# A change to a kernel

A Trainium2 kernel in raw Bass. Each change is traced through the code before it is run; then its result is given, and at the end why.

## The inputs

From the reference program:

~~~python
D_MODEL = 1024
BATCH = 1
SEQ = 256
DEPTH = 2
HEAD_DIM = 64
MLA_HEADS = 8
MLA_Q_RANK = 192
MLA_KV_RANK = 128
MLA_NOPE = 64
MLA_ROPE = 32
MLA_V = 64
ROPE_THETA = 10000.0
FOX_HEADS = 8
DSA_HEADS = 8
IDX_HEADS = 8
IDX_DIM = 32
DSA_MAX_TOPK = 256
N_BRANCH = 3
BRANCH_WIDTH = MLA_HEADS * MLA_V
D_FF = 2816
CONV_WIDTH = 3
Q_BLOCK = 128
LN_EPS = 1e-5
RMS_EPS = 1e-6
DEEPNORM_ALPHA = (2 * DEPTH) ** 0.25
DEEPNORM_BETA = (8 * DEPTH) ** -0.25
SPLIT_SIZES = (
    MLA_Q_RANK, MLA_KV_RANK, MLA_ROPE,
    FOX_HEADS * HEAD_DIM, FOX_HEADS * HEAD_DIM, FOX_HEADS * HEAD_DIM, FOX_HEADS,
    DSA_HEADS * HEAD_DIM, HEAD_DIM, HEAD_DIM,
    IDX_HEADS * IDX_DIM, IDX_DIM, IDX_HEADS,
    N_BRANCH * D_MODEL,
)
D_IN = sum(SPLIT_SIZES)
kernel_name = 'hybrid_mla_fox_dsa_deepnorm'
_drawn_inputs = setup_inputs
def setup_inputs(seed: int = 0) -> dict:
    key = jax.random.key(seed)
    ks = jax.random.split(key, 20)
    f32 = jnp.float32
    nrm = lambda k, shape, scale: jax.random.normal(k, shape, f32) * scale
    x = nrm(ks[0], (BATCH, SEQ, D_MODEL), 1.0)
    start = jax.random.randint(ks[1], (BATCH, 1), 0, 1024, dtype=jnp.int32)
    positions = start + jnp.arange(SEQ, dtype=jnp.int32)[None, :]
    w_in = nrm(ks[2], (DEPTH, D_MODEL, D_IN), D_MODEL ** -0.5)
    b_gate = nrm(ks[3], (DEPTH, N_BRANCH, D_MODEL), 0.02)
    b_forget = 1.0 + 3.0 * jax.random.uniform(ks[4], (DEPTH, FOX_HEADS), f32)
    mla_q_norm = 1.0 + nrm(ks[5], (DEPTH, MLA_Q_RANK), 0.02)
    mla_kv_norm = 1.0 + nrm(ks[6], (DEPTH, MLA_KV_RANK), 0.02)
    mla_w_uq = nrm(ks[7], (DEPTH, MLA_Q_RANK, MLA_HEADS * (MLA_NOPE + MLA_ROPE)), MLA_Q_RANK ** -0.5)
    mla_w_ukv = nrm(ks[8], (DEPTH, MLA_KV_RANK, MLA_HEADS * (MLA_NOPE + MLA_V)), MLA_KV_RANK ** -0.5)
    w_branch = nrm(ks[9], (DEPTH, N_BRANCH, BRANCH_WIDTH, D_MODEL), DEEPNORM_BETA * BRANCH_WIDTH ** -0.5)
    w_out = nrm(ks[10], (DEPTH, D_MODEL, D_MODEL), DEEPNORM_BETA * D_MODEL ** -0.5)
    ln1_g = 1.0 + nrm(ks[11], (DEPTH, D_MODEL), 0.02)
    ln1_b = nrm(ks[12], (DEPTH, D_MODEL), 0.02)
    ffn_w_up = nrm(ks[13], (DEPTH, D_MODEL, 2 * D_FF), D_MODEL ** -0.5)
    ffn_conv_w = nrm(ks[14], (DEPTH, CONV_WIDTH, D_FF), CONV_WIDTH ** -0.5)
    ffn_conv_b = nrm(ks[15], (DEPTH, D_FF), 0.02)
    ffn_w_down = nrm(ks[16], (DEPTH, D_FF, D_MODEL), DEEPNORM_BETA * D_FF ** -0.5)
    ln2_g = 1.0 + nrm(ks[17], (DEPTH, D_MODEL), 0.02)
    ln2_b = nrm(ks[18], (DEPTH, D_MODEL), 0.02)
    return {'x': x, 'positions': positions, 'w_in': w_in, 'b_gate': b_gate, 'b_forget': b_forget,
            'mla_q_norm': mla_q_norm, 'mla_kv_norm': mla_kv_norm, 'mla_w_uq': mla_w_uq, 'mla_w_ukv': mla_w_ukv,
            'w_branch': w_branch, 'w_out': w_out, 'ln1_g': ln1_g, 'ln1_b': ln1_b,
            'ffn_w_up': ffn_w_up, 'ffn_conv_w': ffn_conv_w, 'ffn_conv_b': ffn_conv_b, 'ffn_w_down': ffn_w_down,
            'ln2_g': ln2_g, 'ln2_b': ln2_b}
def setup_inputs(seed=0):
    import zlib
    import numpy as np
    out = dict(_drawn_inputs(seed))
    spreads = {}
    factors = {'b_gate': 8.0, 'mla_q_norm': 8.0, 'mla_kv_norm': 8.0, 'ffn_conv_b': 8.0}
    for name, (base, spread) in spreads.items():
        noise = np.random.default_rng([zlib.crc32(name.encode()), seed]).standard_normal(out[name].shape)
        drawn = base * np.exp(spread * noise) if base else spread * noise
        out[name] = __import__('jax').numpy.asarray(drawn.astype(out[name].dtype))
    for name, factor in factors.items():
        out[name] = (out[name] * factor).astype(out[name].dtype)
    return out
~~~

## The kernel

This version passes the check below. Parts that the changes do not touch are left out, as marked.

~~~python
from contextlib import ExitStack
import numpy as np
import concourse.bass as bass
from concourse import mybir
F32 = mybir.dt.float32
F32R = mybir.dt.float32r
BF16 = mybir.dt.bfloat16
I32 = mybir.dt.int32
ACT = mybir.ActivationFunctionType
ALU = mybir.AluOpType
AX = mybir.AxisListType
P = 128
T = 256
NT = T // P
DM = 1024
KD = DM // P
H = 8
NB = 3
HD = 64
ROPE = 32
HALF = ROPE // 2
QK = HD + ROPE
QR = 192
KVR = 128
IH, IDIM = 8, 32
# ... lines 26 to 28 left out
DEPTH = 2
# ... lines 30 to 35 left out
TOK_COLS = [(C_CQ, QR + KVR + ROPE), (C_SV, HD), (C_FL, H), (C_IW, IH)]
Z_CQ, Z_CKV, Z_KR = 0, QR, QR + KVR
Z_SV, Z_FL, Z_IW = QR + KVR + ROPE, QR + KVR + ROPE + HD, QR + KVR + ROPE + HD + H
ZW = Z_IW + IH
PANEL = 2048
A_AT, FV_AT, FQ_AT, UQ_AT, FK_AT, KEYS_AT, IQ_AT, UKV_AT, SQ_AT = 0, 2, 4, 6, 7, 9, 10, 11, 12
GATE_AT = 14
BR_AT = GATE_AT + NB * KD // 2
OUT_AT = BR_AT + 2 * NB
UP_AT = OUT_AT + 4
DOWN_AT = UP_AT + FT
DOWN_K = [4, 3, 3, 3, 3, 3, 3]
NP = DOWN_AT + 2 * len(DOWN_K)
NGATED = 4
NHI, NLO = 4, 6
# ... lines 51 to 56 left out
SLOTS = NB * H
# ... lines 58 to 64 stand in the diff
B_TOK = ((0, 1), (2, 3))
# ... lines 66 to 68 left out
B_KV = ((0, 1), (2, 3))
B_CUM = 4
B_BIAS = (4, 5)
B_INDEX = (0, 1, 2, 3)
# ... lines 73 to 79 stand in the diff
FEATURE_NO = {p: sum(n for q, n in FEATURES if q < p) for p, _ in FEATURES}
# ... lines 81 to 87 stand in the diff
    feature_product=7, features_by_act=10, features_by_dve=5,
    latent_squares=1, latent_rms=1, latents_normed=1, latents_turned=1, latents_scaled=1, latents_hi=1, latents_lo=1,
    mla_q_product=1, mla_q_ready=NT, rotations_ready=1, queries_rotated=1, rotated=1, mla_kv_product=3,
# ... lines 91 to 99 stand in the diff
    merged_lo_ready=KD,
# ... lines 101 to 103 left out
def build_program(nc, x, positions, w_in, b_gate, b_forget, q_norm, kv_norm, w_uq, w_ukv, w_branch, w_out,
                  ln1_g, ln1_b, w_up, conv_w, conv_b, w_down, ln2_g, ln2_b, out):
    ctx = ExitStack()
    with ctx:
        def sb(name, shape, dt=F32):
            return ctx.enter_context(nc.sbuf_tensor(name, shape, dt))
        def sem(name):
            return ctx.enter_context(nc.semaphore(name))
# ... lines 112 to 117 stand in the diff
        s_x_hi_ready = sem("x_hi_ready")
        s_x_lo_ready = sem("x_lo_ready")
        s_vectors_turned = sem("vectors_turned")
        s_vectors_ready = sem("vectors_ready")
# ... lines 122 to 149 left out
        s_decay_spread = sem("decay_spread")
# ... lines 151 to 157 stand in the diff
        s_gate_ready = sem("gate_ready")
        s_head_turned = sem("head_turned")
        s_head_ready = sem("head_ready")
# ... lines 161 to 166 stand in the diff
        s_turned_odd_ready = sem("turned_odd_ready")
# ... lines 168 to 185 left out
        s_hidden_hi_ready = sem("hidden_hi_ready")
# ... lines 187 to 192 stand in the diff
        s_keys_copied = ctx.enter_context(nc.semaphore("keys_copied"))
        s_const = ctx.enter_context(nc.semaphore("constants_ready"))
        s_setup = ctx.enter_context(nc.semaphore("setup_steps"))
# ... lines 196 to 201 stand in the diff
            return l > 0 and p in EARLY
        def turn_of(l, p):
            return l * NP + p - sum((m, q) < (l, p) for m in range(1, DEPTH) for q in EARLY)
        def slot_of(l, p, n):
            return n + p - A_AT if is_early(l, p) else turn_of(l, p) % n
# ... lines 207 to 212 left out
        ps = ctx.enter_context(nc.psum_tensor("ps", [P, 8, 512], F32))
# ... lines 214 to 217 left out
        x_tok = sb("x_tok", [P, NT, DM])
        xt_hi = sb("xt_hi", [P, KD, T], F32R)
        xt_lo = sb("xt_lo", [P, KD, T], F32R)
        ident = sb("ident", [P, P])
# ... lines 222 to 224 left out
        dist = sb("dist", [P, NT, T])
        cos = sb("cos_t", [P, NT, HALF])
        sin = sb("sin_t", [P, NT, HALF])
        ang = sb("ang", [P, NT, HALF])
        angc = sb("angc", [P, NT, HALF])
        vecs = sb("vecs", [P, P])
        vec_t = sb("vec_t", [P, P])
        bg2 = sb("bg2", [P, NB * KD])
        bfor = sb("bfor", [P, H])
        eps = sb("eps", [P, 2])
        with ExitStack() as over:
# ... lines 236 to 243 stand in the diff
        V_END = V_KN + 1
        def sized(stack):
            return lambda name, shape, dt=F32: stack.enter_context(nc.sbuf_tensor(name, shape, dt))
        with ExitStack() as att:
            sa = sized(att)
            z1 = sa("z1", [P, NT, ZW])
            gates_early = sa("gates_early", [P, SLOTS // 2, T])
            with ExitStack() as over:
                so = sized(over)
                rel_first = so("rel_first", [P, 4, T])
# ... lines 254 to 305 left out
        with ExitStack() as ffn:
# ... lines 307 to 320 left out
            scratch = sf("scratch", [P, 4])
            with ExitStack() as over:
                early_raw = over.enter_context(nc.sbuf_tensor("early_raw", [P, 2, 4 * ZW], F32))
            early_lo = sf("early_lo", [P, 2, 4 * ZW], F32R)
        with ExitStack() as start:
            ss = sized(start)
            pos_row = ss("pos_row", [P, T], I32)
            pos_col = ss("pos_col", [P, NT], I32)
            pos_f = ss("pos_f", [P, T])
            pos_c = ss("pos_c", [P, NT])
            freq = ss("freq", [P, HALF])
            turns = ss("turns", [P, NT, HALF])
        SPAN = (slice(0, P), slice(P, 3 * P))
        ROUND = 1.5 * 2 ** 23
        TWO_PI = (6.28125, 0.0019340515136718750, float(np.float32(2 * np.pi - 6.28125 - 0.0019340515136718750)))
        PI_BELOW = 3.1415925
# ... lines 337 to 339 left out
        def panel_raw(l, p):
            return early_raw[:, p - A_AT, :] if is_early(l, p) else raw[:, slot_of(l, p, NLO), :]
        def panel_lo(l, p):
            return early_lo[:, p - A_AT, :] if is_early(l, p) else w_lo[:, slot_of(l, p, NLO), :]
        def panel_hi(l, p):
            return early_hi[:, p - A_AT, :] if is_early(l, p) else w_hi[:, slot_of(l, p, NHI), :]
# ... lines 346 to 354 left out
        def even_slot_pair(s, lag):
            i, odd = divmod(s - lag, 2)
            return [i] if not odd and 0 <= i < PAIRS else []
# ... lines 358 to 363 left out
        def keys_values(c, t):
            src = ps[:, B_KV[c][t], :].rearrange("p (h n) -> p h n", n=2 * HD)
            k = k_tok[:, t, 4 * QK * c:4 * QK * (c + 1)].rearrange("p (h n) -> p h n", n=QK)
            v = v_tok[:, t, 4 * HD * c:4 * HD * (c + 1)].rearrange("p (h n) -> p h n", n=HD)
            return k[:, :, 0:HD], src[:, :, 0:HD], v, src[:, :, HD:2 * HD]
        def proj_psum(u):
            return ps[:, B_PROJ[u % len(B_PROJ)], 0:T]
# ... lines 371 to 380 stand in the diff
        def view(flat, k, ncol, k0=0, nk=None):
            nk = k - k0 if nk is None else nk
            return flat[:, 0:k * ncol].rearrange("p (k n) -> p k n", k=k)[:, k0:k0 + nk, :]
        def halves(l, p):
# ... lines 385 to 428 left out
            if p < DOWN_AT:
# ... lines 430 to 435 stand in the diff
                    for i in range(2)]
        def panel_extents(p):
# ... lines 438 to 445 left out
            if p >= DOWN_AT:
                return [(P, slice(0, 512 * DOWN_K[(p - DOWN_AT) % len(DOWN_K)]))]
            return [(P, slice(0, PANEL))]
# ... lines 449 to 469 stand in the diff
        def _(pe):
            def product(dst, a_hi, a_lo, b_hi, b_lo, first, last):
                pe.matmul(dst, a_hi, b_hi, start=first, stop=False)
                pe.matmul(dst, a_hi, b_lo, start=False, stop=False)
                return pe.matmul(dst, a_lo, b_hi, start=False, stop=last)
            def panel(l, p, k, ncol):
                pe.wait_ge(s_weights_lo, at("weights_lo", l, p + 1))
                return view(panel_hi(l, p), k, ncol), view(panel_lo(l, p), k, ncol)
            def token_half(l, p, t, k_of, nk, ncol, lhs, dst, first, last):
                whi, wlo = view(panel_hi(l, p), nk, ncol), view(panel_lo(l, p), nk, ncol)
# ... lines 480 to 484 left out
            def by_token(l, p, k_of, nk, ncol, lhs, banks, first, last):
                pe.wait_ge(s_weights_lo, at("weights_lo", l, p + 1))
                for t in range(NT):
                    yield t, token_half(l, p, t, k_of, nk, ncol, lhs, ps[:, banks[t], 0:ncol], first, last)
            def one_token_first(l, panels, lhs, turn):
                for t in range(NT):
                    for n, (p, c, k_of, nk, first, last) in enumerate(panels):
# ... lines 492 to 498 left out
                        if t == 1:
                            ins.then_inc(s_panel_used, 1)
                        elif last:
                            ins.then_inc(s_residual_product, 1)
            def keep_clock_up(bank, n):
                for _ in range(n):
# ... lines 505 to 514 stand in the diff
                                           ident[:])
# ... lines 516 to 525 stand in the diff
            def token_panel_half(l, t, chunk, half):
                first, ncol = ((A_AT, ZW), (FV_AT, H * HD))[chunk]
                if t == 0:
                    pe.wait_ge(s_weights_lo, at("weights_lo", l, first + half + 1))
                pe.wait_ge(s_x_lo_ready, at("x_lo_ready", l, 2 * t + half + 1))
# ... lines 531 to 646 left out
            def head_operands(l, h):
                if h == 0:
                    pe.wait_ge(s_rotated, at("rotated", l, 1))
                    pe.wait_ge(s_queries_rotated, at("queries_rotated", l, 1))
                    pe.wait_ge(s_features_by_act, at("features_by_act", l, 10))
                else:
                    pe.wait_ge(s_head_ready, at("head_ready", l, h))
                for t in range(NT):
                    pe.transpose(ps[0:QK, B_QK, P * t:P * t + P], q_tok[:, t, QK * h:QK * h + QK], ident[:])
                    ins = pe.transpose(ps[0:QK, B_QK, T + P * t:T + P * t + P], k_tok[:, t, QK * h:QK * h + QK], ident[:])
                ins.then_inc(s_head_turned, 1)
# ... lines 658 to 748 left out
            def turn_up(l, f):
                pe.wait_ge(s_up_tokens_ready, at("up_tokens_ready", l, UP_BY_TOKEN + f + 1))
                for i in range(2):
                    for t in range(NT):
                        ins = pe.transpose(ps[:, B_UP[f % len(B_UP)], T * i + P * t:T * i + P * t + P],
                                           u_tok[:, t, f, P * i:P * i + P], ident[:])
                ins.then_inc(s_up_turned, 1)
# ... lines 756 to 774 stand in the diff
# ... lines 775 to 798 left out
# ... lines 799 to 806 stand in the diff
                        scores(l, i)
                    for i in even_slot_pair(s, LAG_T):
# ... lines 809 to 840 left out
        def _(act):
            def split_hi(l, p):
                if l == DEPTH:
                    return
                act.wait_ge(loaded[slot_of(l, p, NLO)], loaded_count(l, p))
                if used_before(l, p, NHI):
                    act.wait_ge(s_panel_used, used_before(l, p, NHI))
                for n, cols in panel_extents(p):
                    ins = act.activation(panel_hi(l, p)[0:n, cols], panel_raw(l, p)[0:n, cols], ACT.Copy)
                ins.then_inc(s_weights_hi, 1)
# ... lines 851 to 894 left out
            def head_out(l, h):
                act.wait_ge(s_head_turned, at("head_turned", l, h + 1))
                if h >= 2:
                    act.wait_ge(s_scores_ready, at("scores_ready", l, 4 + h // 2))
                act.activation(qks[0:QK, h % 2, :, :], ps[0:QK, B_QK, :].rearrange("p (a t) -> p a t", a=2),
                               ACT.Copy).then_inc(s_head_ready, 1)
# ... lines 901 to 940 left out
            def load_vectors(l):
# ... lines 942 to 950 left out
                ):
                    act.dma_start(dst, src).then_inc(s_vecs, 16)
            def load_norm(l, g, b):
# ... lines 954 to 982 stand in the diff
# ... lines 983 to 1017 left out
                    if p == FV_AT + 1:
                        act.wait_ge(s_forget_logits_ready, at("forget_logits_ready", l, 1))
                        act.activation(fe[:], fe[:], ACT.Exp)
                        act.drain()
                        act.activation(fl[:], fe[:], ACT.Ln, bias=1.0).then_inc(s_forget_logs_ready, 1)
                features_out(l, SQ_AT + 1)
# ... lines 1024 to 1031 stand in the diff
                        softmax_exp(l, i, 0)
# ... lines 1033 to 1045 stand in the diff
                split_hi(l, OUT_AT + 1)
# ... lines 1047 to 1097 left out
                if l < DEPTH - 1:
# ... lines 1099 to 1106 stand in the diff
                dve.wait_ge(s_weights_hi, at("weights_hi", l, p + 1))
                for n, cols in panel_extents(p):
                    ins = dve.tensor_tensor(panel_lo(l, p)[0:n, cols], panel_raw(l, p)[0:n, cols],
                                            panel_hi(l, p)[0:n, cols].bitcast(F32), ALU.subtract)
                ins.then_inc(s_weights_lo, 1)
            def x_lo(l, j, t, half):
                dve.wait_ge(s_x_hi_ready, at("x_hi_ready", l, 4 * j + 2 * t + half + 1))
                dst, src = x_half(t, half)
# ... lines 1115 to 1175 left out
            def rotate_keys(l):
# ... lines 1177 to 1180 left out
                dve.tensor_copy(kt[:, :, :, HD:QK],
                                kr[:, :, None, :].broadcast_to([P, NT, H, ROPE])).then_inc(s_rotated, 1)
            def forget_logits(l):
                dve.drain()
                dve.tensor_tensor(fx[:], z1[:, :, Z_FL:Z_FL + H], bfor[:, None, :].broadcast_to([P, NT, H]), ALU.add)
                dve.drain()
                dve.scalar_tensor_tensor(fe[:], fx[:], -1.0, fx[:], ALU.mult, ALU.min).then_inc(s_forget_logits_ready, 1)
# ... lines 1188 to 1210 stand in the diff
                dve.match_replace(ixw[:, SPAN[t]], top8[:], ixw[:, SPAN[t]], TAKEN)
            def selection(l):
                dve.drain()
                dve.tensor_scalar(selm[:], ixw[:], (LOWEST + TAKEN) / 2, MASKED, ALU.is_gt, ALU.mult)
                dve.drain()
                dve.tensor_tensor(selm[:], selm[:], mask3[:], ALU.add)
            def row_least(l, i):
                b, j = divmod(i, 4)
                dve.wait_ge(s_scores_ready, at("scores_ready", l, i + 1))
                if i >= 2:
# ... lines 1221 to 1228 stand in the diff
                        src, dst = ps[:, B_S[a], SPAN[t]], prob[:, i % 2, a, SPAN[t]]
                        if b == DSA:
                            dve.scalar_tensor_tensor(dst, dist[:, t, 0:P * (t + 1)], 2.0 ** -(8 * (h + 1) / H), src,
                                                     ALU.mult, ALU.add)
                    if b == DSA:
                        dve.drain()
                    for t in range(NT):
                        src, dst = ps[:, B_S[a], SPAN[t]], prob[:, i % 2, a, SPAN[t]]
                        if b == DSA:
                            src = dst
                        if b == FOX:
                            more = decay_first[:, h, :] if t == 0 else decay[:, h, :]
                        else:
                            more = (None, mask3, selm)[b][:, SPAN[t]]
# ... lines 1243 to 1256 stand in the diff
            def outputs_lo(l, i):
                dve.wait_ge(s_outputs_hi_ready, at("outputs_hi_ready", l, i + 1))
                hi, lo = outputs(i)
                dve.tensor_tensor(lo, ps[:, B_O, 0:T], hi.bitcast(F32),
                                  ALU.subtract).then_inc(s_outputs_lo_ready, 1)
            def merge(l, q, tiles=range(4)):
                n, c = divmod(q, 2)
                if q == 0 and 0 in tiles:
                    dve.wait_ge(s_gate_ready, at("gate_ready", l, SLOTS))
                for jj in tiles:
                    u, gate = KD * n + 4 * c + jj, KD * W_BRANCH[n] + 4 * c + jj
                    if jj == 3:
                        dve.wait_ge(s_panel_used, at("panel_used", l, BR_AT + q + 1))
                    else:
                        dve.wait_ge(s_proj_product, at("proj_product", l, 3 * q + jj + 1))
                    if u >= KD + NGATED:
                        dve.wait_ge(s_merged_added, at("merged_added", l, u - KD - NGATED + 1))
                    dst = merged[:, u, :] if n == 0 else gated[:, u % NGATED, :]
                    dve.scalar_tensor_tensor(dst, gate_at(gate), 1.0, proj_psum(u), ALU.add,
                                             ALU.mult).then_inc(s_proj_gated, 1)
# ... lines 1277 to 1319 left out
            def hidden(l, f, buf, first):
# ... lines 1321 to 1323 left out
                dve.tensor_tensor(hf[:, buf, :], ge[:, buf, :], ps[:, B_UP[f % len(B_UP)], T:2 * T], ALU.mult).then_inc(s_hidden_ready, 1)
            def hidden_lo(l, f, buf):
# ... lines 1326 to 1331 stand in the diff
            dve.drain()
# ... lines 1333 to 1373 stand in the diff
                    if p in (FK_AT, FK_AT + 1):
                        fox_keys(l, p)
                    if p == KEYS_AT:
# ... lines 1377 to 1383 stand in the diff
                    if p == 1:
# ... lines 1385 to 1402 left out
                        log_forget(l)
# ... lines 1404 to 1430 stand in the diff
                merged_lo(l, 1)
                split_lo(l, OUT_AT + 1)
# ... lines 1433 to 1484 left out
        def _(pool):
# ... lines 1486 to 1492 left out
            pool.tensor_copy(ident_b[:], ident[:]).then_inc(s_const, 1)
# ... lines 1494 to 1496 left out
                                         pattern=[[-1, P]], channel_multiplier=1)
# ... lines 1498 to 1518 stand in the diff
                        pool.wait_ge(s_merged_added, at("merged_added", l, u - 2 * KD + 1))
                    pool.tensor_tensor(merged[:, u % KD, :], merged[:, u % KD, :], gated[:, u % NGATED, :],
                                       ALU.add).then_inc(s_merged_added, 1)
# ... lines 1522 to 1533 left out
~~~

## The check

Each version is built for the chip and then run in the instruction-level simulator with its race detector on. The run must end, and the outputs must be finite and agree with the reference within bounds. A version can fail by a data race, a semaphore race, a deadlock, NaN or inf, wrong values, a read of memory that it has not written, or a refusal by the build. The simulator fills memory that was never written with NaN and refuses most reads of bytes that still belong to an earlier tile.

## Change 1, to the kernel above

~~~diff
--- before.py
+++ after.py
@@ -58,7 +58,7 @@
 PAIRS = SLOTS // 2
 FOX, MLA, DSA = 0, 1, 2
 W_BRANCH = (1, 0, 2)
-LAG_S, LAG_E, LAG_T, LAG_V = 2, 3, 4, 5
+LAG_S, LAG_E, LAG_T, LAG_V = 1, 2, 3, 4
 LAST_SLOT = 2 * (PAIRS - 1) + LAG_V
 HEAD_ROWS = (HD, QK, HD)
 B_S, B_PT, B_GATE, B_O, B_QK = (0, 1), (2, 3), (4, 5), 6, 7
@@ -73,7 +73,7 @@
 B_PROJ = (4, 5, 7)
 B_R = ((2, 3), (0, 1))
 B_X = ((4, 5), (6, 7))
-B_VEC = 3
+B_VEC = (4, 3)
 B_UP = (6, 7, 4, 5)
 B_UP_TOK = (2, 0, 4)
 FEATURES = ((FQ_AT, 2), (FQ_AT + 1, 2), (FK_AT, 2), (FK_AT + 1, 2), (KEYS_AT, 1), (IQ_AT, 2), (SQ_AT, 2), (SQ_AT + 1, 2))
@@ -81,7 +81,7 @@
 FEATURE_TILES = sum(n for _, n in FEATURES)
 BY_DVE = {FK_AT, FK_AT + 1, KEYS_AT}
 PER = dict(
-    weights_hi=NP, weights_lo=NP, panel_used=NP,
+    weights_hi=NP, weights_lo=NP, panel_used=NP, first_hi=1, first_lo=1,
     x_ready_0=4, x_ready_1=4, x_turned=4 * NT, x_hi_ready=4 * NT, x_lo_ready=4 * NT,
     vectors_turned=1, vectors_ready=1, gate_bias_ready=1,
     tokens_product=2, tokens_even_ready=2, tokens_odd_ready=2,
@@ -91,9 +91,9 @@
     mla_kv_even_ready=2, mla_kv_odd_ready=2,
     forget_logits_ready=1, forget_logs_ready=1, log_forgets_ready=1, decay_product=1, decay_ready=1,
     decay_turned=4, decay_spread=4, decay_masked=1,
-    index_product=NT, index_relu_ready=NT, index_head_added=NT, index_masked=NT, selection_ready=1,
+    index_product=NT, index_relu_ready=NT, index_masked=NT, selection_ready=1,
     gate_product=SLOTS // 2, gate_ready=SLOTS, head_turned=H, head_ready=H,
-    scores_ready=PAIRS, maxima_ready=SLOTS, probs_ready=SLOTS, probs_normed=SLOTS,
+    scores_ready=PAIRS, maxima_ready=SLOTS, probs_ready=SLOTS, sums_inverted=PAIRS, probs_normed=SLOTS,
     probs_turned=SLOTS, turned_even_ready=PAIRS, turned_odd_ready=PAIRS,
     pair_output=PAIRS, outputs_hi_ready=PAIRS, outputs_lo_ready=PAIRS,
     proj_product=NB * KD * 3 // 4, proj_gated=NB * KD, merged_added=(NB - 1) * KD, merged_hi_ready=KD,
@@ -112,6 +112,8 @@
         s_weights_hi = sem("weights_hi")
         s_weights_lo = sem("weights_lo")
         s_panel_used = sem("panel_used")
+        s_first_hi = sem("first_hi")
+        s_first_lo = sem("first_lo")
         s_x_ready_0 = sem("x_ready_0")
         s_x_ready_1 = sem("x_ready_1")
         s_x_turned = sem("x_turned")
@@ -151,7 +153,6 @@
         s_decay_masked = sem("decay_masked")
         s_index_product = sem("index_product")
         s_index_relu_ready = sem("index_relu_ready")
-        s_index_head_added = sem("index_head_added")
         s_index_masked = sem("index_masked")
         s_selection_ready = sem("selection_ready")
         s_gate_product = sem("gate_product")
@@ -161,6 +162,7 @@
         s_scores_ready = sem("scores_ready")
         s_maxima_ready = sem("maxima_ready")
         s_probs_ready = sem("probs_ready")
+        s_sums_inverted = sem("sums_inverted")
         s_probs_normed = sem("probs_normed")
         s_probs_turned = sem("probs_turned")
         s_turned_even_ready = sem("turned_even_ready")
@@ -187,6 +189,7 @@
         s_hidden_lo_ready = sem("hidden_lo_ready")
         loaded = [ctx.enter_context(nc.semaphore(f"w_loaded{i}")) for i in range(NLO + len(EARLY))]
         s_in = ctx.enter_context(nc.semaphore("inputs_loaded"))
+        s_first_in = ctx.enter_context(nc.semaphore("first_half_loaded"))
         s_x_in = [ctx.enter_context(nc.semaphore(f"x_loaded{t}")) for t in range(NT)]
         s_vecs = ctx.enter_context(nc.semaphore("vectors_loaded"))
         s_gb = ctx.enter_context(nc.semaphore("norm_vectors_loaded"))
@@ -196,6 +199,8 @@
         s_out = ctx.enter_context(nc.semaphore("outputs_stored"))
         def at(name, l, count):
             return l * PER[name] + count
+        def normed(l, j, half):
+            return 4 * l + 2 * j + half - 1
         def later(l, p, n):
             return divmod(l * NP + p + n, NP)
         def is_early(l, p):
@@ -236,8 +241,6 @@
             early_hi = over.enter_context(nc.sbuf_tensor("early_hi", [P, 2, PANEL], F32R))
         ot_hi = sb("ot_hi", [P, 8, T], F32R)
         ot_lo = sb("ot_lo", [P, 8, T], F32R)
-        waited = sb("waited", [P, NT + 1])
-        taken = sb("taken", [P, NT + PAIRS])
         V_CW, V_CB, V_BG = 0, 3 * FT, 4 * FT
         V_QN = V_BG + NB * KD
         V_KN = V_QN + 2
@@ -371,10 +374,12 @@
         def feature_psum(p, i):
             return ps[:, B_FEAT[(FEATURE_NO[p] + i) % 2], 0:T]
         inv_freq = (np.float32(THETA) ** (-np.arange(HALF, dtype=np.float32) / np.float32(HALF))).astype(np.float32)
-        def loads(p):
-            return 2 if p != KEYS_AT and p not in (A_AT, A_AT + 1) else 3 if p == KEYS_AT else 2 + len(TOK_COLS) - 1
+        def loads(l, p):
+            if p in (A_AT, A_AT + 1):
+                return len(TOK_COLS) + (1 if (l, p) != (0, 0) else 0)
+            return 3 if p == KEYS_AT else 2
         def loaded_count(l, p):
-            return 16 * sum(loads(g % NP) for g in range(l * NP + p + 1)
+            return 16 * sum(loads(*divmod(g, NP)) for g in range(l * NP + p + 1)
                             if slot_of(*divmod(g, NP), NLO) == slot_of(l, p, NLO))
         def weight_rows(w, l, r0, nr, c0, ncol):
             return w[bass.ds(l, 1), r0:r0 + nr, c0:c0 + ncol].rearrange("a (k p) n -> p (a k) n", p=P)
@@ -430,6 +435,13 @@
                 return up_halves(l, s, p - UP_AT)
             c, g = divmod(p - DOWN_AT, len(DOWN_K))
             return cut(w_down, P * sum(DOWN_K[:g]), DOWN_K[g], 512 * c, 512)
+        def first_panel(half):
+            panel, rows, to = view(panel_raw(0, A_AT), 4, ZW), 256 * half, 0
+            pieces = []
+            for c, n in TOK_COLS:
+                pieces.append((panel[:, 2 * half:2 * half + 2, to:to + n], weight_rows(w_in, 0, rows, 256, c, n)))
+                to += n
+            return pieces
         def up_halves(l, s, f):
             return [(view(s, KD, 2 * P)[:, :, P * i:P * i + P],
                      w_up[bass.ds(l, 1), :, bass.ds(f * P + DFF * i, P)].rearrange("a (k p) n -> p (a k) n", p=P))
@@ -449,21 +461,27 @@
         block = ctx.enter_context(nc.Block())
         @block.sync
         def _(sp):
-            for t in range(NT):
-                sp.dma_start(x_tok[:, t, :], x[0, P * t:P * t + P, :]).then_inc(s_x_in[t], 16)
+            for half in range(2):
+                cols = slice(512 * half, 512 * half + 512)
+                sp.dma_start(x_tok[:, 0, cols], x[0, 0:P, cols]).then_inc(s_x_in[0], 16)
+            for dst, src in first_panel(0)[:2]:
+                sp.dma_start(dst, src).then_inc(s_first_in, 16)
+            for dst, src in first_panel(1):
+                sp.dma_start(dst, src).then_inc(loaded[slot_of(0, 0, NLO)], 16)
+            sp.dma_start(x_tok[:, 1, :], x[0, P:2 * P, :]).then_inc(s_x_in[1], 16)
             for l in range(DEPTH):
                 for p in range(NP):
                     if used_before(l, p, NLO):
                         sp.wait_ge(s_panel_used, used_before(l, p, NLO))
-                    for dst, src in halves(l, p):
+                    for dst, src in halves(l, p) if (l, p) != (0, 0) else []:
                         sp.dma_start(dst, src).then_inc(loaded[slot_of(l, p, NLO)], 16)
             for t in range(NT):
                 for half in range(2):
                     cols = slice(512 * half, 512 * half + 512)
                     if t == 0:
-                        sp.wait_ge(s_x_ready_0, DEPTH * PER["x_ready_0"] + half + 1)
+                        sp.wait_ge(s_x_ready_0, normed(DEPTH, 0, half))
                     else:
-                        sp.wait_ge(s_x_ready_1, DEPTH * PER["x_ready_1"] + half + 1)
+                        sp.wait_ge(s_x_ready_1, normed(DEPTH, 0, half))
                     sp.dma_start(out[0, P * t:P * t + P, cols], x_tok[:, t, cols]).then_inc(s_out, 16)
             sp.wait_ge(s_out, 16 * 2 * NT)
         @block.tensor
@@ -505,10 +523,12 @@
                     pe.matmul(ps[:, bank, 0:P], ident_b[:], ident_b[:], start=True, stop=True)
             def turn_x(l, j, t):
                 for half in range(2):
-                    if t == 0:
-                        pe.wait_ge(s_x_ready_0, at("x_ready_0", l, 2 * j + half + 1))
+                    if l == 0 and j == 0:
+                        pe.wait_ge(s_x_in[t], 16 if t else 16 * (half + 1))
+                    elif t == 0:
+                        pe.wait_ge(s_x_ready_0, normed(l, j, half))
                     else:
-                        pe.wait_ge(s_x_ready_1, at("x_ready_1", l, 2 * j + half + 1))
+                        pe.wait_ge(s_x_ready_1, normed(l, j, half))
                     for k in range(KD // 2):
                         kk = KD // 2 * half + k
                         ins = pe.transpose(ps[:, B_X[t][half], P * k:P * k + P], x_tok[:, t, P * kk:P * kk + P],
@@ -516,10 +536,27 @@
                     ins.then_inc(s_x_turned, 1)
             def turn_vectors(l):
                 pe.wait_ge(s_vecs, 16 * N_VECS * (l + 1))
-                pe.transpose(ps[:, B_VEC, 0:P], vecs[:], ident[:]).then_inc(s_vectors_turned, 1)
+                pe.transpose(ps[:, B_VEC[l], 0:P], vecs[:], ident[:]).then_inc(s_vectors_turned, 1)
+            def first_token_panel():
+                whi, wlo = view(panel_hi(0, A_AT), 4, ZW), view(panel_lo(0, A_AT), 4, ZW)
+                for t in range(NT):
+                    if t == 1:
+                        turn_x(0, 0, 1)
+                    pe.wait_ge(s_x_lo_ready, 2 * t + 1)
+                    for k in range(4):
+                        if t == 0 and k == 0:
+                            pe.wait_ge(s_first_lo, 1)
+                        if t == 0 and k == 2:
+                            pe.wait_ge(s_weights_lo, 1)
+                        tok = slice(P * t, P * t + P)
+                        ins = product(ps[:, B_TOK[0][t], 0:ZW], xt_hi[:, k, tok], xt_lo[:, k, tok], whi[:, k, :], wlo[:, k, :],
+                                      k == 0, False)
+                ins.then_inc(s_panel_used, 1)
             def token_panel(l, chunk, half):
-                at, ncol = ((A_AT, ZW), (FV_AT, H * HD))[chunk]
-                for t, ins in by_token(l, at + half, 4 * half, 4, ncol, (xt_hi, xt_lo), B_TOK[chunk], half == 0, half == 1):
+                if chunk == 0:
+                    pe.wait_ge(s_x_lo_ready, at("x_lo_ready", l, 4))
+                first, ncol = ((A_AT, ZW), (FV_AT, H * HD))[chunk]
+                for t, ins in by_token(l, first + half, 4 * half, 4, ncol, (xt_hi, xt_lo), B_TOK[chunk], half == 0, half == 1):
                     if half == 1 and t == 0:
                         ins.then_inc(s_tokens_product, 1)
                 ins.then_inc(s_panel_used, 1)
@@ -756,19 +793,15 @@
             pe.wait_ge(s_const, N_CONST)
             for l in range(DEPTH):
                 if l == 0:
-                    before = {0: 48, 1: 24}
-                    for t in range(NT):
-                        keep_clock_up(B_X[1][1], before[t])
-                        turn_x(l, 0, t)
-                    keep_clock_up(2, 8)
-                    pe.wait_ge(s_x_lo_ready, at("x_lo_ready", l, 3))
-                    token_panel(l, 0, 0)
+                    keep_clock_up(B_X[1][1], 20)
+                    turn_x(l, 0, 0)
+                    keep_clock_up(B_X[1][1], 24)
+                    first_token_panel()
+                    token_panel(l, 0, 1)
+                    token_panel(l, 1, 0)
                     turn_vectors(l)
-                    pe.wait_ge(s_x_lo_ready, at("x_lo_ready", l, 4))
-                    token_panel(l, 0, 1)
+                    token_panel(l, 1, 1)
                     pe.wait_ge(s_vectors_ready, at("vectors_ready", l, 1))
-                    token_panel(l, 1, 0)
-                    token_panel(l, 1, 1)
                 else:
                     token_panel_half(l, 0, 0, 0)
                     turn_vectors(l)
@@ -799,8 +832,8 @@
                 for s in range(LAST_SLOT + 1):
                     if s < SLOTS:
                         gate_tile(l, s)
-                    if H <= s < 2 * H:
-                        head_operands(l, s - H)
+                    if H - 1 <= s < 2 * H - 1:
+                        head_operands(l, s - H + 1)
                     if SLOTS <= s:
                         branch_panel(l, s - SLOTS, (0, 1))
                     for i in even_slot_pair(s, LAG_S):
@@ -954,29 +987,36 @@
                 one = bass.ds(l, 1)
                 act.dma_start(ln_g[:], g[one].rearrange("a d -> (a d)").partition_broadcast(P)).then_inc(s_gb, 16)
                 act.dma_start(ln_b[:], b[one].rearrange("a d -> (a d)").partition_broadcast(P)).then_inc(s_gb, 16)
+            for dst, src in first_panel(0)[2:]:
+                act.dma_start(dst, src).then_inc(s_first_in, 16)
             act.dma_start(pos_row[:], positions.partition_broadcast(P)).then_inc(s_in, 16)
             act.dma_start(pos_col[:], positions.rearrange("a (t p) -> p (a t)", p=P),
                           allow_slow_non_contiguous=True).then_inc(s_in, 16)
             act.wait_ge(s_setup, 1)
-            act.wait_ge(s_x_in[0], 16)
-            for i in range(2):
-                act.activation(scratch[:, i:i + 1], eps[:, 0:1], ACT.Copy).then_inc(s_x_ready_0, 1)
-            act.wait_ge(s_x_in[1], 16)
-            for i in range(2, 4):
-                act.activation(scratch[:, i:i + 1], eps[:, 0:1], ACT.Copy).then_inc(s_x_ready_1, 1)
+            act.activation(scratch[:, 0:1], eps[:, 0:1], ACT.Copy)
             for l in range(DEPTH):
                 if l == 0:
                     x_hi(l, 0, 0)
-                    split_hi(l, 0)
+                    for half in range(2):
+                        cols = slice(2 * ZW * half, 2 * ZW * half + 2 * ZW)
+                        if half == 0:
+                            act.wait_ge(s_first_in, 16 * len(TOK_COLS))
+                        else:
+                            act.wait_ge(loaded[slot_of(0, 0, NLO)], loaded_count(0, 0))
+                        ins = act.activation(panel_hi(0, 0)[:, cols], panel_raw(0, 0)[:, cols], ACT.Copy)
+                        if half == 0:
+                            ins.then_inc(s_first_hi, 1)
+                        else:
+                            ins.then_inc(s_weights_hi, 1)
                     x_hi(l, 0, 1)
+                    split_hi(l, 1)
                     load_vectors(l)
-                    split_hi(l, 1)
                 for p in range(GATE_AT):
                     if l == 0 or p >= 2:
                         split_hi(*later(l, p, 2))
-                    if p == 0:
+                    if p == (FV_AT if l == 0 else 0):
                         act.wait_ge(s_vectors_turned, at("vectors_turned", l, 1))
-                        act.activation(vec_t[:], ps[:, B_VEC, 0:P], ACT.Copy).then_inc(s_vectors_ready, 1)
+                        act.activation(vec_t[:], ps[:, B_VEC[l], 0:P], ACT.Copy).then_inc(s_vectors_ready, 1)
                     if p in (A_AT + 1, FV_AT + 1):
                         tokens_out(l, p // 2)
                     if p in (FQ_AT, FQ_AT + 1, IQ_AT, SQ_AT):
@@ -1024,8 +1064,6 @@
                 index_relu(l, 1)
                 act.wait_ge(s_gate_bias_ready, at("gate_bias_ready", l, 1))
                 for s in range(LAST_SLOT + 1):
-                    if s % 2 == 0 and s < SLOTS:
-                        split_hi(l, GATE_AT + s // 2 + 2)
                     for i in even_slot_pair(s, LAG_T + 1):
                         probs_odd_out(l, i)
                     for i in even_slot_pair(s, LAG_E):
@@ -1033,13 +1071,16 @@
                         softmax_exp(l, i, 1)
                     for i in even_slot_pair(s, LAG_V + 1):
                         outputs_hi(l, i)
+                    if s % 2 == 1 and s < SLOTS:
+                        split_hi(l, GATE_AT + s // 2 + 2)
                     if s < SLOTS:
                         gate(l, s)
-                    if H <= s < 2 * H:
-                        head_out(l, s - H)
+                    if H - 1 <= s < 2 * H - 1:
+                        head_out(l, s - H + 1)
                     if SLOTS <= s:
                         split_hi(l, BR_AT + s - SLOTS + 2)
                 outputs_hi(l, PAIRS - 1)
+                split_hi(l, BR_AT + 5)
                 split_hi(l, OUT_AT)
                 merged_hi(l, 0)
                 merged_hi(l, 1)
@@ -1099,8 +1140,6 @@
                     x_hi(l + 1, 0, 1)
         @block.vector
         def _(dve):
-            def take_wait(n):
-                dve.memset(taken[:, n:n + 1], 0.0)
             def split_lo(l, p):
                 if l == DEPTH:
                     return
@@ -1188,23 +1227,10 @@
             def log_forget(l):
                 dve.wait_ge(s_forget_logs_ready, at("forget_logs_ready", l, 1))
                 dve.scalar_tensor_tensor(fx[:], fx[:], 0.0, fl[:], ALU.min, ALU.subtract).then_inc(s_log_forgets_ready, 1)
-            def index_scores(l, t):
-                dve.wait_ge(s_index_relu_ready, at("index_relu_ready", l, t + 1))
-                rel, keys = (rel_first, rel_second)[t], P * (t + 1)
-                for h in range(IH):
-                    w = z1[:, t, Z_IW + h:Z_IW + h + 1]
-                    r = rel[:, h % 4, keys * (h // 4):keys * (h // 4) + keys]
-                    if h == 0:
-                        ins = dve.tensor_scalar(ix[:, SPAN[t]], r, w, None, ALU.mult)
-                    else:
-                        dve.drain()
-                        ins = dve.scalar_tensor_tensor(ix[:, SPAN[t]], r, w, ix[:, SPAN[t]], ALU.mult, ALU.add)
-                ins.then_inc(s_index_head_added, 1)
             def take_eight(l, n):
                 t = n // (TOPK // 8)
                 if n % (TOPK // 8) == 0:
                     dve.wait_ge(s_index_masked, at("index_masked", l, t + 1))
-                    take_wait(t)
                 dve.drain()
                 dve.max(top8[:], ixw[:, SPAN[t]])
                 dve.drain()
@@ -1221,8 +1247,6 @@
                     dve.wait_ge(s_probs_turned, at("probs_turned", l, 2 * i - 2))
                 if i == 0:
                     dve.wait_ge(s_decay_masked, at("decay_masked", l, 1))
-                if b != DSA:
-                    take_wait(NT + i)
                 for a in range(2):
                     h = 2 * j + a
                     for t in range(NT):
@@ -1243,14 +1267,9 @@
                         ins = dve.tensor_tensor_reduce(dst, src, more, 1.0, 3.0e38, ALU.add, ALU.min,
                                                        accum_out=least[:, i % 2, a, t:t + 1])
                     ins.then_inc(s_maxima_ready, 1)
-            def normalise(l, i, a):
-                dve.wait_ge(s_probs_ready, at("probs_ready", l, 2 * i + a + 1))
-                dve.reciprocal(rinv[:, i % 2, a, :], rsum[:, i % 2, a, :])
-                dve.drain()
-                for t in range(NT):
-                    p = prob[:, i % 2, a, SPAN[t]]
-                    ins = dve.tensor_scalar(p, p, rinv[:, i % 2, a, t:t + 1], None, ALU.mult)
-                ins.then_inc(s_probs_normed, 1)
+            def invert_sums(l, i):
+                dve.wait_ge(s_probs_ready, at("probs_ready", l, 2 * i + 2))
+                dve.reciprocal(rinv[:, i % 2, :, :], rsum[:, i % 2, :, :]).then_inc(s_sums_inverted, 1)
             def probs_even_out(l, i):
                 dve.wait_ge(s_probs_turned, at("probs_turned", l, 2 * i + 1))
                 dve.tensor_copy(pts[:, 0, :], ps[:, B_PT[0], 0:3 * P]).then_inc(s_turned_even_ready, 1)
@@ -1326,6 +1345,31 @@
                 dve.wait_ge(s_hidden_hi_ready, at("hidden_hi_ready", l, f + 1))
                 dve.tensor_tensor(tile_at(ht_lo, f), hf[:, buf, :], tile_at(ht_hi, f).bitcast(F32),
                                       ALU.subtract).then_inc(s_hidden_lo_ready, 1)
+            def positions_turned():
+                dve.wait_ge(s_in, 32)
+                dve.tensor_copy(pos_f[:], pos_row[:])
+                dve.tensor_copy(pos_c[:], pos_col[:])
+                dve.drain()
+                for t in range(NT):
+                    dve.tensor_scalar(dist[:, t, :], pos_f[:], pos_c[:, t:t + 1], None, ALU.subtract)
+                    dve.tensor_scalar(ang[:, t, :], freq[:], pos_c[:, t:t + 1], None, ALU.mult)
+                dve.drain()
+                dve.scalar_tensor_tensor(dist[:], dist[:], -1.0, dist[:], ALU.mult, ALU.max)
+                dve.tensor_scalar(turns[:], ang[:], 1.0 / (2 * np.pi), ROUND, ALU.mult, ALU.add)
+                dve.drain()
+                dve.tensor_scalar(turns[:], turns[:], -ROUND, None, ALU.add)
+                dve.drain()
+                for part in TWO_PI:
+                    dve.scalar_tensor_tensor(ang[:], turns[:], -part, ang[:], ALU.mult, ALU.add)
+                    dve.drain()
+                dve.tensor_scalar(angc[:], ang[:], np.pi / 2, None, ALU.add)
+                dve.drain()
+                dve.tensor_scalar(turns[:], angc[:], np.pi, -2 * np.pi, ALU.is_gt, ALU.mult)
+                dve.drain()
+                dve.tensor_tensor(angc[:], angc[:], turns[:], ALU.add)
+                dve.drain()
+                dve.tensor_scalar(ang[:], ang[:], PI_BELOW, -PI_BELOW, ALU.min, ALU.max)
+                dve.tensor_scalar(angc[:], angc[:], PI_BELOW, -PI_BELOW, ALU.min, ALU.max).then_inc(s_setup, 1)
             dve.memset(eps[:, 0:1], LN_EPS)
             dve.memset(eps[:, 1:2], RMS_EPS)
             dve.memset(vecs[:], 0.0)
@@ -1333,41 +1377,30 @@
             dve.memset(freq[:, 0:1], float(inv_freq[0])).then_inc(s_setup, 1)
             for j in range(1, HALF):
                 dve.memset(freq[:, j:j + 1], float(inv_freq[j]))
-            dve.wait_ge(s_in, 32)
-            dve.tensor_copy(pos_f[:], pos_row[:])
-            dve.tensor_copy(pos_c[:], pos_col[:])
-            dve.drain()
-            for t in range(NT):
-                dve.tensor_scalar(dist[:, t, :], pos_f[:], pos_c[:, t:t + 1], None, ALU.subtract)
-                dve.tensor_scalar(ang[:, t, :], freq[:], pos_c[:, t:t + 1], None, ALU.mult)
-            dve.drain()
-            dve.scalar_tensor_tensor(dist[:], dist[:], -1.0, dist[:], ALU.mult, ALU.max)
-            dve.tensor_scalar(turns[:], ang[:], 1.0 / (2 * np.pi), ROUND, ALU.mult, ALU.add)
-            dve.drain()
-            dve.tensor_scalar(turns[:], turns[:], -ROUND, None, ALU.add)
-            dve.drain()
-            for part in TWO_PI:
-                dve.scalar_tensor_tensor(ang[:], turns[:], -part, ang[:], ALU.mult, ALU.add)
-                dve.drain()
-            dve.tensor_scalar(angc[:], ang[:], np.pi / 2, None, ALU.add)
-            dve.drain()
-            dve.tensor_scalar(turns[:], angc[:], np.pi, -2 * np.pi, ALU.is_gt, ALU.mult)
-            dve.drain()
-            dve.tensor_tensor(angc[:], angc[:], turns[:], ALU.add)
-            dve.drain()
-            dve.tensor_scalar(ang[:], ang[:], PI_BELOW, -PI_BELOW, ALU.min, ALU.max)
-            dve.tensor_scalar(angc[:], angc[:], PI_BELOW, -PI_BELOW, ALU.min, ALU.max).then_inc(s_setup, 1)
             dve.wait_ge(s_const, N_CONST)
             for l in range(DEPTH):
                 if l == 0:
                     x_lo(l, 0, 0, 0)
                     x_lo(l, 0, 0, 1)
+                    for half in range(2):
+                        cols = slice(2 * ZW * half, 2 * ZW * half + 2 * ZW)
+                        if half == 0:
+                            dve.wait_ge(s_first_hi, 1)
+                        else:
+                            dve.wait_ge(s_weights_hi, 1)
+                        ins = dve.tensor_tensor(panel_lo(0, 0)[:, cols], panel_raw(0, 0)[:, cols],
+                                                panel_hi(0, 0)[:, cols].bitcast(F32), ALU.subtract)
+                        if half == 0:
+                            ins.then_inc(s_first_lo, 1)
+                        else:
+                            ins.then_inc(s_weights_lo, 1)
                     x_lo(l, 0, 1, 0)
-                    split_lo(l, 0)
                     x_lo(l, 0, 1, 1)
                     split_lo(l, 1)
+                    split_lo(l, 2)
+                    positions_turned()
                 for p in range(GATE_AT):
-                    if l == 0 or p >= 2:
+                    if p >= (1 if l == 0 else 2):
                         split_lo(*later(l, p, 2))
                     if p in (A_AT + 1, FV_AT + 1):
                         tokens_out(l, p // 2)
@@ -1377,7 +1410,7 @@
                         shared_keys(l)
                     if p == UQ_AT + 1:
                         rotate_queries(l)
-                    if p == 0:
+                    if p == FV_AT + 1:
                         dve.wait_ge(s_vectors_ready, at("vectors_ready", l, 1))
                         dve.tensor_scalar(bg2[:], vec_t[:, V_BG:V_BG + NB * KD], 0.5, None,
                                           ALU.mult).then_inc(s_gate_bias_ready, 1)
@@ -1404,27 +1437,26 @@
                     if p == FK_AT + 1:
                         rotate_keys(l)
                 for s in range(LAST_SLOT + 1):
-                    if s % 2 == 0 and s < SLOTS:
-                        split_lo(l, GATE_AT + s // 2 + 2)
-                    for i in even_slot_pair(s, LAG_E):
-                        row_least(l, i)
                     for i in even_slot_pair(s, LAG_T + 1):
                         probs_even_out(l, i)
                     for i in even_slot_pair(s, LAG_E):
-                        normalise(l, i, 0)
-                        normalise(l, i, 1)
+                        row_least(l, i)
+                    for i in even_slot_pair(s, LAG_E + 1):
+                        invert_sums(l, i)
                     for i in even_slot_pair(s, LAG_V + 1):
                         outputs_lo(l, i)
-                    if s < NT:
-                        index_scores(l, s)
+                    if SLOTS <= s:
+                        merge(l, s - SLOTS)
+                        split_lo(l, BR_AT + s - SLOTS + 2)
+                    if s % 2 == 1 and s < SLOTS:
+                        split_lo(l, GATE_AT + s // 2 + 2)
                     if 2 <= s < 18:
                         take_eight(l, s - 2)
-                    if s == 18:
+                    if s == 17:
                         selection(l)
-                    if SLOTS <= s:
-                        split_lo(l, BR_AT + s - SLOTS + 2)
-                        merge(l, s - SLOTS)
                 outputs_lo(l, PAIRS - 1)
+                merge(l, 3)
+                split_lo(l, BR_AT + 5)
                 split_lo(l, OUT_AT)
                 merge(l, 4)
                 merged_lo(l, 0)
@@ -1498,21 +1530,37 @@
             ins.then_inc(s_const, 1)
             pool.affine_select(out=tri[:, 0:P], in_=tri[:, 0:P], compare_op=ALU.is_ge, fill=0.0, base=0,
                                pattern=[[1, P]], channel_multiplier=-1).then_inc(s_const, 1)
-            def take_wait(n):
-                pool.tensor_tensor(waited[:, n:n + 1], eps[:, 0:1], eps[:, 0:1], ALU.mult)
             pool.wait_ge(s_const, N_CONST)
             pool.wait_ge(s_setup, 1)
             for l in range(DEPTH):
                 pool.wait_ge(s_decay_spread, at("decay_spread", l, 4))
-                take_wait(NT)
                 causal = dict(compare_op=ALU.is_ge, fill=MASKED, base=0, pattern=[[0, H], [-1, P]], channel_multiplier=1)
                 pool.affine_select(out=decay_first[:], in_=decay[:, :, 0:P], **causal)
                 pool.affine_select(out=decay[:, :, P:T], in_=decay[:, :, P:T], **causal).then_inc(s_decay_masked, 1)
                 for t in range(NT):
-                    pool.wait_ge(s_index_head_added, at("index_head_added", l, t + 1))
-                    take_wait(t)
+                    pool.wait_ge(s_index_relu_ready, at("index_relu_ready", l, t + 1))
+                    rel, keys = (rel_first, rel_second)[t], P * (t + 1)
+                    for h in range(IH):
+                        w = z1[:, t, Z_IW + h:Z_IW + h + 1]
+                        r = rel[:, h % 4, keys * (h // 4):keys * (h // 4) + keys]
+                        if h == 0:
+                            pool.tensor_scalar(ix[:, SPAN[t]], r, w, 1.0, ALU.mult, ALU.mult)
+                        else:
+                            pool.tensor_scalar(r, r, w, 1.0, ALU.mult, ALU.mult)
+                    for h in range(1, IH):
+                        r = rel[:, h % 4, keys * (h // 4):keys * (h // 4) + keys]
+                        pool.drain()
+                        pool.tensor_tensor(ix[:, SPAN[t]], ix[:, SPAN[t]], r, ALU.add)
+                    pool.drain()
                     pool.affine_select(out=ixw[:, SPAN[t]], in_=ix[:, SPAN[t]], compare_op=ALU.is_ge, fill=LOWEST,
                                        base=P * t, pattern=[[-1, P * (t + 1)]], channel_multiplier=1).then_inc(s_index_masked, 1)
+                for i in range(PAIRS):
+                    pool.wait_ge(s_sums_inverted, at("sums_inverted", l, i + 1))
+                    for a in range(2):
+                        for t in range(NT):
+                            p = prob[:, i % 2, a, SPAN[t]]
+                            ins = pool.tensor_scalar(p, p, rinv[:, i % 2, a, t:t + 1], 1.0, ALU.mult, ALU.mult)
+                        ins.then_inc(s_probs_normed, 1)
                 for u in range(KD, NB * KD):
                     pool.wait_ge(s_proj_gated, at("proj_gated", l, u + 1))
                     if u >= 2 * KD:
~~~

### Trace

1. Hunks in diff order.
 - Lags become 1, 2, 3, 4, so `LAST_SLOT` goes from 27 to 26.
 - `B_VEC` becomes (4, 3).
 - `PER` and the semaphores gain `first_hi`, `first_lo` and `sums_inverted`, and lose `index_head_added`. `s_first_in` is added.
 - `normed` is added. `waited` and `taken` are removed.
 - `loads(l, p)` and `first_panel` cut panel (0, 0) into two row halves.
 - SP loads token tile 0 of x as two column halves on `s_x_in[0]`, then panel pieces, then tile 1.
 - PE: new waits in `turn_x`, new `first_token_panel`, new start order, heads one slot earlier.
 - ACT: startup increments removed, panel 0 split by halves, splits moved to odd slots, `split_hi(l, BR_AT + 5)` added.
 - DVE: `index_scores` and `normalise` removed, `invert_sums` added, `positions_turned` moved later, `merge(l, 3)` added.
 - Pool: takes the index sum and the probability scaling.

2. Counts of `s_x_ready_0`. The old wait was 4l+2j+half+1 and ACT gave two startup increments. Those are removed, and `normed` returns 4l+2j+half-1. For l=0, j=1 the waits are 1 and 2. For l=1, j=0 they are 3 and 4. For `DEPTH` they are 7 and 8, against 8 increments in all. Both forms shift by two, so the counts agree.

3. The x load. SP runs, for half 0 and half 1, `sp.dma_start(x_tok[:, 0, cols], x[0, 0:P, cols]).then_inc(s_x_in[0], 16)`. Nothing stands between the two transfers, so both are in flight on one semaphore, which ends at 32. PE runs `pe.wait_ge(s_x_in[t], 16 if t else 16 * (half + 1))`. Half 0 waits for 16 and half 1 for 32.
 Can the value 16 come from anything other than the first transfer? The Trainium skill page on DMA says that a transfer's increments arrive separately from the engines that carry it, and that two transfers in flight sharing one semaphore let a threshold pass before the first has landed. It also says that one queue does not make completion first-in first-out. For example, 9 increments of half 0 and 7 of half 1 give 16. The transposes of k = 0 to 3 would then read unwritten columns of `x_tok[:, 0, 0:512]`. The wait at 32 is whole. The wait at 16 can be met by different increments, and no printed line closes it.

4. Panel (0, 0). `len(TOK_COLS)` is 4. `first_panel(0)` gives two pieces on SP and two on ACT, all on `s_first_in`. ACT waits for 64, the full total, so the mixture there is harmless. `first_panel(1)` gives four to `loaded[0]`, and `loads(0, 0)` is 4, so the wait is 64, again the total. Panel 6, which reuses the raw slot, is held by `used_before`. Columns 0 to 863 are half 0 and 864 to 1727 half 1, matching k = 0, 1 and k = 2, 3 of the view. This closes.

5. `first_token_panel`. At t=0, k=0 it waits `s_first_lo` 1; at k=2 it waits `s_weights_lo` 1. ACT writes both high halves before `x_hi(l, 0, 1)`, and DVE both low halves before `x_lo(l, 0, 1, 0)`, so the turn of tile 1 after t=0 makes no cycle. `s_x_lo_ready` 1 then 3 cover the first halves of the two tiles; `token_panel` waits 4 for the rest. `s_panel_used` rises once for panel 0.

6. `B_VEC[0]` = 4. Token panels (1, 0) and (1, 1) hold banks 2 and 3 around `turn_vectors`, so bank 3 is avoided. Bank 4 held `B_X[0][0]`, and its readers finished before `x_lo_ready` 4, which PE had waited for. Later users of bank 4 are in lines left out.

7. `positions_turned` now runs after `split_lo(l, 2)`. Its `pos_row`, `pos_f` and `turns` belong to `start`, opened after `att` closed, so they share the base where `z1` lies: 2·432·4 = 3456 bytes against about 2.3 KB. ACT's `tokens_out` at p=1 may write `z1`. Is it behind the move? PE's product needs only `weights_lo` 2, which precedes the move. ACT's wait for the second `s_setup` increment is in a left-out line; whether it comes before p=1 cannot be settled. A data race remains possible.

8. Slots. Scores of pair i come at 2i+1, `row_least` at 2i+2, `invert_sums` and the turn at 2i+3, and even output copies and the value product at 2i+4. Pair 4 at slot 9 needs heads 0 and 1, turned at slots 7 and 8. `head_out` of head 2 waits for five scores, which PE issues at slot 9 after head 2's transposes; no cycle. Pair 8's `row_least` at slot 18 follows `selection` at 17. The last `take_eight` is n=15 at s=17, before it.

9. Pool scaling. `invert_sums` waits `probs_ready` 2i+2, then `s_sums_inverted` lets Pool read `rinv[:, i % 2]`. The buffer's reuse at i+2 follows `row_least(i+2)`, which waits `probs_turned` 2i+2, hence after Pool's scaling of pair i. The operands are SBUF tensors with a `[P, 1]` scalar, legal for Pool.

10. Pool index sum. It writes head 0's product to `ix` and scales `rel` in place for heads 1 to 7, then adds seven times with a drain before each. It waits `index_relu_ready`, and DVE waits `index_masked`. `rel_first` lies in an `over` scope that shares space with a later allocation in left-out lines; `row_least(0)` at s=2 runs before `take_eight`'s wait. If `prob` lies there, nothing printed orders it. This stays open.

11. Tail. Slots 24 to 26 cover branch panels 0 to 2. ACT and DVE gain `BR_AT + 5`, and DVE gains `merge(l, 3)`. The splits reach BR+1 at slot 23 and BR+4 at 26, so the sequence is complete. PE's work for panel 3 must come in lines 809 to 840, which are left out; whether they start from `LAST_SLOT` is not visible. `merge(3)` waits on Pool's `merged_added` only after pair 11 is scaled, without a cycle.

12. Weighing. Steps 7, 10 and 11 rest on lines left out. Step 3 is complete on printed lines and is met at the first PE transposes: one semaphore, two unordered transfers, and a wait at an intermediate total. The forecast is a semaphore race on `s_x_in[0]`. Second is a data race on the `start` region against `z1`.

Verdict before the run: it fails with a semaphore race (chance of passing: 27 in 100).

### Result

The version failed with a semaphore race.

~~~text
SemaphoreRace: PE (I-527) waits for semaphore $188 x_loaded0 >= 16, which can be met by SP (I-52) (incremented it to 16) and also by SP (I-53) (incremented it to 32): on hardware the wait may pass after either.
~~~

## Trying a fix

Step 3 found this fault: I-527 is PE's half-0 wait for 16 on `x_loaded0`, and I-52 and I-53 are likely SP's two column-half loads of token tile 0. Each half needs its own semaphore, which keeps the early start that one wait for 32 would lose.

~~~diff
--- before.py
+++ after.py
@@ -192,4 +192,5 @@
         s_first_in = ctx.enter_context(nc.semaphore("first_half_loaded"))
         s_x_in = [ctx.enter_context(nc.semaphore(f"x_loaded{t}")) for t in range(NT)]
+        s_x_first = ctx.enter_context(nc.semaphore("x_first_half_loaded"))
         s_vecs = ctx.enter_context(nc.semaphore("vectors_loaded"))
         s_gb = ctx.enter_context(nc.semaphore("norm_vectors_loaded"))
@@ -464,5 +465,5 @@
             for half in range(2):
                 cols = slice(512 * half, 512 * half + 512)
-                sp.dma_start(x_tok[:, 0, cols], x[0, 0:P, cols]).then_inc(s_x_in[0], 16)
+                sp.dma_start(x_tok[:, 0, cols], x[0, 0:P, cols]).then_inc(s_x_in[0] if half else s_x_first, 16)
             for dst, src in first_panel(0)[:2]:
                 sp.dma_start(dst, src).then_inc(s_first_in, 16)
@@ -525,5 +526,5 @@
                 for half in range(2):
                     if l == 0 and j == 0:
-                        pe.wait_ge(s_x_in[t], 16 if t else 16 * (half + 1))
+                        pe.wait_ge(s_x_in[t] if t or half else s_x_first, 16)
                     elif t == 0:
                         pe.wait_ge(s_x_ready_0, normed(l, j, half))
~~~

Each of the three x semaphores now receives one transfer of 16, and PE waits for that full count before the matching transposes, so no wait can be met by another load. One semaphore is added; the last number printed, $188, leaves room below 256. The main risk is a fault that the first one hid: the `start` region against `z1` from step 7, or `rel_first` against a later allocation from step 10. Both rest on left-out lines. Chance of passing: 66 in 100.

The patched version read memory that it had not written, or went out of bounds.

~~~text
RuntimeError: Attempt to read data for sbuf tensor pos_f (id: 92) accessed memory that's potentially conflicting with
  - z1 (line 250, 
~~~

### A second try, on top of the first

The first fault is gone, and a second one that it hid now shows, the one that step 7 left open. The message is cut after `z1 (line 250,`. It names a read of `pos_f`, which lies in `start`, on the base that `z1` also uses. `positions_turned` reads `pos_f`, but change 1 put it after `split_lo(l, 1)` and `split_lo(l, 2)`. The former raises `weights_lo` to 2, all that PE still needs from DVE's splits for `token_panel(l, 0, 1)` and `tokens_product`; ACT's `tokens_out(l, 0)` then likely writes `z1` while DVE is still at the positions. A repair has to finish all reads in `start` before that increment. Calling `positions_turned` just before `split_lo(l, 1)` does so, needs no space or semaphore, and still leaves it behind x and panel (0, 0).

~~~diff
--- before.py
+++ after.py
@@ -1398,7 +1398,7 @@
                     x_lo(l, 0, 1, 0)
                     x_lo(l, 0, 1, 1)
+                    positions_turned()
                     split_lo(l, 1)
                     split_lo(l, 2)
-                    positions_turned()
                 for p in range(GATE_AT):
                     if p >= (1 if l == 0 else 2):
~~~

DVE now reads everything in `start` before the increment of `weights_lo` to 2, and PE's `tokens_product` needs that count, so the writes of `z1` come later. `positions_turned` waits only for `s_in` at 32, whose two loads ACT issues before its loop, so no cycle arises, and all counts stay. The main risk is the overlay of `rel_first` from step 10, where Pool may still read while `row_least` writes, and the left-out tail of step 11. Chance of passing: 66 in 100.

The patched version passed the check.

The last run confirms that the two patches together pass the check; the patched version was not run on a chip. Both cure their faults: each x transfer has its own semaphore and wait, and the reads of `start` are done before `weights_lo` reaches 2. The second try said that a repair has to finish them before that increment; that is one repair, and a wait ahead of the write of `z1`, or space of its own for `start`, would order or separate them too. What is given up is part of the later placing of `positions_turned`: the low splits of panels 1 and 2 now wait behind it and `s_in`. That ACT's `tokens_out(l, 0)` wrote `z1`, and that it waits for `tokens_product` before it writes, was a guess at left-out lines, so the account of the second cure rests on them.

## Why change 1 failed

The deciding rule comes from the Trainium skill's page on DMA: engines finish independently and each posts its own +1, so where unordered transfers in flight share a semaphore, only a wait for their full total proves that one has landed. The starting kernel had one x transfer on each semaphore of `s_x_in`.

A chip could be harmed too: the skill page reports stale reads from this pattern, and here the transposes of columns 0 to 511 could read bytes not yet landed (not run).

The second fault has its own rule: buffers that share bytes need every use of those bytes by the earlier one ordered before the first write to them by the later one. In the starting kernel DVE did all the position work before its loop, so before any `weights_lo` increment that the token products wait for.

The trace in hindsight. The forecast was right. Step 3 decided it, with the totals 16 and 32 and the mixture 9 + 7.

Step 7 named the second fault as possible, and the run of the first try showed it: a read of `pos_f` on space shared with `z1`. It came as a refused read of conflicting memory, where the step spoke of a data race.

The lines of steps 10 and 11 stand unchanged in the patched version, so those doubts did not fail in the simulator.

To carry over. When a change cuts one DMA into pieces, check each wait on their semaphore: with two unordered transfers in flight, only the full total proves that a piece has landed, so an earlier wait needs a semaphore of its own, or the second transfer must be ordered after that wait or after the first has completed. When a change moves work later, check also whether its buffers share space with what is written next.
